# A change to a kernel

A Trainium2 kernel in Tile. Each change is traced through the code before it is run; then its result is given, and at the end why.

## The inputs

From the reference program:

~~~python
D_MODEL = 1024
BATCH = 1
SEQ = 256
DEPTH = 1
GRID_W = 64
CTX_LEN = 256
D_FOURIER = 512
F_GROUPS = 4
F_GROUP_DIM = D_FOURIER // F_GROUPS
D_RNN = 1024
RNN_HEADS = 8
RNN_BLOCK = D_RNN // RNN_HEADS
CONV_W = 4
CONV_LEFT = 2
LRU_C = 8.0
COL_R0 = D_FOURIER
COL_G0 = COL_R0 + D_RNN
COL_M0 = COL_G0 + D_RNN
D_IN = COL_M0 + 2 * D_MODEL
N_EXPERTS = 32
TOP_K = 4
D_EXPERT = 1024
SWIGLU_ALPHA = 1.702
SWIGLU_LIMIT = 7.0
MOE_BLOCK = 256
EPS = 1e-6
kernel_name = "hybrid_fnet_rglru_moe_dit_block"
_drawn_inputs = setup_inputs
def setup_inputs(seed: int = 0) -> dict:
    key = jax.random.key(seed)
    ks = jax.random.split(key, 32)
    f32 = jnp.float32
    nrm = lambda k, s, sc: jax.random.normal(k, s, f32) * sc
    u = jax.random.uniform(ks[16], (DEPTH, 2, D_RNN), f32, 0.9, 0.999)
    a0 = u ** (1.0 / LRU_C)
    lru_lambda = jnp.log(a0) - jnp.log1p(-a0)
    return {
        "x": nrm(ks[0], (BATCH, SEQ, D_MODEL), 1.0),
        "c": nrm(ks[1], (BATCH, D_MODEL), 1.0),
        "ctx": nrm(ks[2], (BATCH, CTX_LEN, D_MODEL), 1.0),
        "c_ctx": nrm(ks[3], (D_MODEL,), 1.0),
        "w_ada": nrm(ks[4], (DEPTH, D_MODEL, 6 * D_MODEL), 0.5 * D_MODEL ** -0.5),
        "b_ada": nrm(ks[5], (DEPTH, 6 * D_MODEL), 0.01),
        "norm1": 1.0 + nrm(ks[6], (DEPTH, D_MODEL), 0.02),
        "w_in": nrm(ks[7], (DEPTH, D_MODEL, D_IN), D_MODEL ** -0.5),
        "conv_w": nrm(ks[8], (DEPTH, CONV_W, D_RNN), CONV_W ** -0.5),
        "conv_b": nrm(ks[9], (DEPTH, D_RNN), 0.01),
        "gate_a_w": nrm(ks[10], (DEPTH, 2, RNN_HEADS, RNN_BLOCK, RNN_BLOCK), RNN_BLOCK ** -0.5),
        "gate_a_b": nrm(ks[11], (DEPTH, 2, D_RNN), 0.01),
        "gate_x_w": nrm(ks[12], (DEPTH, 2, RNN_HEADS, RNN_BLOCK, RNN_BLOCK), RNN_BLOCK ** -0.5),
        "gate_x_b": nrm(ks[13], (DEPTH, 2, D_RNN), 0.01),
        "lru_lambda": lru_lambda,
        "w_fourier": nrm(ks[14], (DEPTH, D_FOURIER, D_MODEL), D_FOURIER ** -0.5),
        "w_rnn": nrm(ks[15], (DEPTH, D_RNN, D_MODEL), D_RNN ** -0.5),
        "w_out": nrm(ks[17], (DEPTH, D_MODEL, D_MODEL), D_MODEL ** -0.5),
        "norm2": 1.0 + nrm(ks[18], (DEPTH, D_MODEL), 0.02),
        "w_router": nrm(ks[19], (DEPTH, D_MODEL, N_EXPERTS), D_MODEL ** -0.5),
        "b_router": nrm(ks[20], (DEPTH, N_EXPERTS), 0.01),
        "w_gu": nrm(ks[21], (DEPTH, N_EXPERTS, D_MODEL, 2 * D_EXPERT), D_MODEL ** -0.5),
        "b_gu": nrm(ks[22], (DEPTH, N_EXPERTS, 2 * D_EXPERT), 0.01),
        "w_down": nrm(ks[23], (DEPTH, N_EXPERTS, D_EXPERT, D_MODEL), D_EXPERT ** -0.5),
        "b_down": nrm(ks[24], (DEPTH, N_EXPERTS, D_MODEL), 0.01),
        "norm_f": 1.0 + nrm(ks[25], (D_MODEL,), 0.02),
    }
def setup_inputs(seed=0):
    import zlib
    import numpy as np
    out = dict(_drawn_inputs(seed))
    spreads = {}
    factors = {'norm1': 5.685,
     'conv_b': 3.313,
     'gate_a_b': 42.756,
     'gate_x_b': 33.135,
     'norm2': 13.02,
     'b_router': 31.158,
     'b_gu': 46.303,
     'b_down': 193.925,
     'norm_f': 22.294}
    for name, (base, spread) in spreads.items():
        noise = np.random.default_rng([zlib.crc32(name.encode()), seed]).standard_normal(out[name].shape)
        drawn = base * np.exp(spread * noise) if base else spread * noise
        out[name] = __import__('jax').numpy.asarray(drawn.astype(out[name].dtype))
    for name, factor in factors.items():
        out[name] = (out[name] * factor).astype(out[name].dtype)
    return out
~~~

## The kernel

This version passes the check below. Parts that the changes do not touch are left out, as marked.

~~~python
import math
from contextlib import ExitStack
import numpy as np
import concourse.bass as bass
import concourse.tile as tile
from concourse import mybir
from concourse._compat import with_exitstack
import concourse._compat as _compat
def _quiet(msg, *args, **kwargs):
    pass
_compat.warn_once_per_call_stack = _quiet
_compat.log.warn_once_per_call_stack = _quiet
F32 = mybir.dt.float32
F32R = mybir.dt.float32r
BF = mybir.dt.bfloat16
I32 = mybir.dt.int32
U32 = mybir.dt.uint32
AF = mybir.ActivationFunctionType
OP = mybir.AluOpType
AX = mybir.AxisListType
ET = mybir.EngineType
P = 128
T = 256
D = 1024
KD = D // P
DF = 512
NE = 32
TOPK = 4
FE = 1024
CAP = 64
SUB = 32
BOTH = 3 * SUB
EPS = 1e-6
ALPHA = 1.702
LIMIT = 7.0
SLOT = 2048
NSLOT = 19
NT2K = 8
CW = 256
LAST = NE
FIRST = 2
BIG = 3e38
LA = 4
WIDTH = 10
LAG = 0.0
ROOM = 3.59
SLACK = 1.55
SPARE = 0
ORDER = "a g0 a R1 a g1 four0 a a M0 four1 R2 g2 G3 G2 g3 a M4 G1 a R3 a g4 M1 g5 G0 M6 a M5 a f0 M2 a g6 g7 M7 M3 a f1 f2 r0 a f3 r1 a a r2 r3 o0 o1 a o2 o3"
KEEP = "179751691773701935118751"
BIAS = 8
HEAD = "ada0 R0 ada1 ada2 ada3 F0 ada4 F1 ada5 ada6 ada7"
STEPS = "p0 s0 l0 R0 p1 n0 s1 l1 p2 s2 l2 F0 p3 mR01 s3 mR02 l3 p4 mF02 F1 s4 mR03 mF03 l4 p5 mR04 s5 p6 mF14 l5 s6 p7 mF05 l6 mF15 s7 mR06 mF06 l7 mF07 mF17 mR07"
SPLIT = {"R0": "APVP", "F0": "VPVP", "F1": "APVP"}
WARM = 10
HEAD_END = 62.0
STEP = {"R": 5.85, "F": 2.95, "g": 2.85, "G": 2.95, "M": 2.95, "f": 2.95, "r": 2.95, "o": 2.95, "four": 2.0, "ada": 1.05}
def order_of(text):
    n = 0
    for w in text.split():
        if w == "a":
            yield "ada", n
            n += 1
        else:
            yield w.rstrip("0123456789"), int(w[-1])
S_C, S_CC, S_N1, S_N2, S_CW, S_CB, S_GA, S_GX, S_LAM, S_END = 0, 8, 16, 24, 32, 64, 72, 88, 104, 120
C_ID, C_UT, C_IO, C_END = 0, 128, 256, 512
B_CH, B_END = 512, 768
N_C = T // 2 + 1
@with_exitstack
def block_kernel(ctx: ExitStack, tc: tile.TileContext, x, cx, small, b_ada, w_ada0, w_ada, w_in, gate_w,
                 w_f, w_r, w_o, w_rt, b_rt, w_gu, b_gu, w_dn, b_dn, nf, c_a, c_b, out):
    nc = tc.nc
    V, S, G, PE = nc.vector, nc.scalar, nc.gpsimd, nc.tensor
    per = ctx.enter_context(tc.tile_pool(name="per", bufs=1))
    tmp = ctx.enter_context(tc.tile_pool(name="tmp", bufs=1))
    rng = ctx.enter_context(tc.tile_pool(name="rng", bufs=NSLOT))
    psp = ctx.enter_context(tc.tile_pool(name="psp", bufs=8, space=bass.MemoryType.PSUM))
    ctx.enter_context(tc.manual_schedule())
    def bank():
        return psp.tile([P, 512], F32, name="bank")
    def t2k(dt=F32):
        return tmp.tile([P, 512], dt, name="t2k", bufs=NT2K)
    def extra(name, shape=(P, 8 * 67)):
        return tmp.tile(list(shape), F32, name=name)
    def square_sum(src, acc):
        junk = tmp.tile([P, src.shape[-1]], BF, name="t2k", bufs=NT2K)
        S.activation(junk, src, AF.Square, accum_out=acc)
    now = [0.0]
    tf = {"A": 0.0, "V": 0.0, "P": 0.0, "D": 0.0}
    at = {}
    def book(e, cost, after=0.0):
        tf[e] = max(tf[e], now[0], after) + cost
        return tf[e]
    def least(after=0.0, **cost):
        return min(cost, key=lambda e: max(tf[e], now[0], after) + cost[e])
    free = [NSLOT]
    held = {}
    todo = []
    def slot(name, dt=F32):
        assert free[0] > 0, name
        free[0] -= 1
        t = rng.tile([P, SLOT], dt, name="slot")
        held[name] = t
        return t
    def drop(*names):
        for name in names:
            del held[name]
            free[0] += 1
    def load(name, src, a):
        t = slot(name)
        if a == 0:
            nc.sync.dma_start(out=t[:src.shape[0], :src.shape[1]], in_=src)
        else:
            nc.sync.dma_start(out=t.rearrange("p (a f) -> p a f", a=a) if a > 1 else t, in_=src)
        at[name] = book("D", 2.6, now[0] + 1.5) + 2.0
    def pump(keep=0):
        while todo and free[0] > keep:
            load(*todo.pop(0))
    def get(name, a):
        while name not in held:
            load(*todo.pop(0))
        return held[name].rearrange("p (a f) -> p a f", a=a)
# ... lines 124 to 155 left out
    sm = t2k()[:S_END, :P]
    nc.sync.dma_start(out=sm, in_=small)
    ca = per.tile([P, C_END], F32, name="ca")
    nc.sync.dma_start(out=ca, in_=c_a)
    ident = ca[:, C_ID:C_ID + P]
    before = ca[:, C_UT:C_UT + P]
    iota1 = ca[:, C_IO:C_IO + T]
    xs = per.tile([P, 2, D], F32, name="xs")
    hc = slot("hc").rearrange("p (t d) -> p t d", t=2)
    hx = slot("hx").rearrange("p (t d) -> p t d", t=2)
    for a, src in ((xs, x), (hc, cx)):
        for t in range(2):
            nc.sync.dma_start(out=a[:, t], in_=src[t * P:(t + 1) * P])
    b0 = t2k()[:2 * KD, :P]
    nc.sync.dma_start(out=b0, in_=b_ada[0:4].rearrange("a (b f) -> (a b) f", f=P))
    tf["D"] = 8.0
    pump(10)
    def ada_bias(g):
        b4 = t2k()[:4]
        nc.sync.dma_start(out=b4, in_=b_ada[4 * g:4 * g + 4])
        return b4
    def hilo(hi, lo, src, n, after=0.0):
        ca, cv = 0.2 + 0.00083 * n, 0.05 + 0.00074 * n
        if least(after, A=ca, V=cv) == "A":
# ... lines 180 to 185 left out
        if least(t, V=cv, P=cp + LAG) == "V":
# ... lines 187 to 190 left out
    def mm3(p, l, r, start, stop):
        PE.matmul(p, lhsT=l[0], rhs=r[0], start=start, stop=False, skip_group_check=True)
        PE.matmul(p, lhsT=l[0], rhs=r[1], start=False, stop=False, skip_group_check=True)
        PE.matmul(p, lhsT=l[1], rhs=r[0], start=False, stop=stop, skip_group_check=True)
    pt = bank()
    PE.transpose(pt[:, :S_END], sm, ident[:S_END, :S_END])
    smT = per.tile([P, S_END], F32, name="smT")
    V.tensor_copy(smT, pt[:, :S_END])
    sg = tmp.tile([P, 16], F32, name="sg")
    S.activation(sg, smT[:, S_C:S_C + 16], AF.Sigmoid)
    sil = tmp.tile([P, KD, 32], F32, name="ct")
# ... lines 202 to 204 left out
    def rstd_of(ss, n):
        v = tmp.tile([P, 4, 4], F32, name="rs", bufs=3)[:, :, :n]
        V.tensor_scalar(v[:, 0], ss, 0.25 / D, 0.25 * EPS, op0=OP.mult, op1=OP.add)
        S.activation(v[:, 1], v[:, 0], AF.Sqrt)
        V.reciprocal(v[:, 2], v[:, 1])
        for t in range(n):
            V.scalar_tensor_tensor(v[:, 3, t:t + 1], v[:, 2, t:t + 1], v[:, 0, t:t + 1], v[:, 1, t:t + 1],
                                   op0=OP.mult, op1=OP.add)
        V.reciprocal(v[:, 3], v[:, 3])
        return v[:, 3]
    lam = smT[:, S_LAM:S_END]
    sp = per.tile([P, 2, 16], F32, name="sp")
    lw = tmp.tile([P, 4, 16], F32, name="lw")
    def decay():
        G.tensor_scalar(lw[:, 0], lam, -1.0, None, op0=OP.mult)
        V.tensor_tensor(lw[:, 1], lam, lw[:, 0], op=OP.min)
        S.activation(lw[:, 1], lw[:, 1], AF.Exp)
        G.tensor_scalar(lw[:, 2], lw[:, 1], 2.0, None, op0=OP.add)
        V.reciprocal(lw[:, 2], lw[:, 2])
        G.tensor_mul(lw[:, 1], lw[:, 1], lw[:, 2])
        G.tensor_mul(lw[:, 2], lw[:, 1], lw[:, 1])
        G.tensor_scalar(lw[:, 3], lw[:, 2], 1.0 / 19, 1.0 / 17, op0=OP.mult, op1=OP.add)
        for j in (15, 13, 11, 9, 7, 5, 3, 1):
            G.tensor_mul(lw[:, 3], lw[:, 3], lw[:, 2])
            G.tensor_scalar(lw[:, 3], lw[:, 3], 1.0 / j, None, op0=OP.add)
        G.tensor_mul(lw[:, 3], lw[:, 3], lw[:, 1])
        G.tensor_scalar(lw[:, 3], lw[:, 3], 16.0, None, op0=OP.mult)
        G.tensor_scalar(lw[:, 0], lw[:, 0], 0.0, 8.0, op0=OP.max, op1=OP.mult)
        G.tensor_add(sp[:, 1], lw[:, 3], lw[:, 0])
        G.tensor_scalar(sp[:, 0], sp[:, 1], 0.5, None, op0=OP.mult)
        G.tensor_scalar(sp[:, 1], sp[:, 1], -1.0, None, op0=OP.mult)
    decay()
    ss = tmp.tile([P, 4], F32, name="ss", bufs=2)
    S.activation(sg[:, 0:1], sg[:, 0:1], AF.Sqrt)
    for i, src in enumerate((xs[:, 0], xs[:, 1], hc[:, 0], hc[:, 1])):
        if i % 2:
            V.scalar_tensor_tensor(hx[:, 1], src, 1.0, src, op0=OP.mult, op1=OP.mult, accum_out=ss[:, i:i + 1])
# ... lines 242 to 244 left out
    def normed(o):
        for t in range(2):
            S.activation(hx[:, t, o], xs[:, t, o], AF.Copy, scale=rs[:, t:t + 1])
        for t in range(2):
            V.tensor_scalar(hc[:, t, o], hc[:, t, o], rs[:, 2 + t:3 + t], None, op0=OP.mult)
    normed(slice(0, 2 * P))
    def ada_step(p, n, k):
        w = get(f"ada{n}", 4)
        for j in range(4):
            PE.matmul(p[32 * j:32 * j + 32], lhsT=sil[:, k, :], rhs=w[:, j], start=k == 0, stop=False,
                      skip_group_check=True)
        drop(f"ada{n}")
    def ada_end(p, b4, m):
        for j in range(4):
            PE.matmul(p[32 * j:32 * j + 32], lhsT=ident[0:4, j:j + 1].to_broadcast([4, 32]), rhs=b4,
                      start=False, stop=True, skip_group_check=True)
        S.activation(m, p, AF.Copy)
        return m
    def ada_cols(m):
        p = bank()
        for c in range(4):
            PE.transpose(p[:, c * P:(c + 1) * P], m[:, c * P:(c + 1) * P], ident)
        return p.rearrange("p (c v j r) -> p c v j r", c=4, v=2, j=2)
    def ada_row(m, j, dst, scale=1.0):
        p = bank()
        PE.matmul(p, lhsT=ident[:, 32 * j:32 * j + 1].to_broadcast([P, P]), rhs=m, start=True, stop=True)
        S.activation(dst, p, AF.Copy, scale=scale)
    sp_of, bk_of = {}, {}
    def split_half(it, j):
# ... lines 274 to 279 left out
        else:
            raw, key, last = get(f"{n}{c}", KD)[:, 4 * j:4 * j + 4], f"{n}{c}", j
        t = slot(f"{n}{c}s{j}", F32R).rearrange("p (s k f) -> p s k f", s=2, k=4)
        at[it, j] = hilo(t[:, 0], t[:, 1], raw, D, at.get(key, 0.0))
        if n == "f":
# ... lines 285 to 288 left out
    def hparts(k, i, o=0, n=T):
        return [h[:, k, o:o + n] for h in hT[i]]
    def pe_R(c, ks):
        if ks[0] == 0:
            bk_of["R", c] = [bank(), bank()]
        for k in ks:
            t = sp_of[("R", c), k // 4]
            for i in range(2):
                for a in range(2):
                    mm3(bk_of["R", c][i][:, a * T:(a + 1) * T], [t[:, s, k % 4, i * P:(i + 1) * P] for s in range(2)],
                        hparts(k, a), k == 0 and a == 0, k == KD - 1)
    def pe_w(it, j, acts):
        if j == 0:
            bk_of[it] = bank()
        t = sp_of[it, j]
        for k in range(4 * j, 4 * j + 4):
            for i in range(2):
                mm3(bk_of[it][:, i * T:(i + 1) * T], [t[:, s, k % 4, i * P:(i + 1) * P] for s in range(2)], acts(k),
                    k == 0 and i == 0, k == KD - 1)
    def pe_t(it, ks, acts):
        if ks[0] == 0:
            bk_of[it] = bank()
        for k in ks:
            t = sp_of[it, k // 4]
            for i in range(2):
                mm3(bk_of[it][:, i * T:(i + 1) * T], acts(k, i), [t[:, s, k % 4] for s in range(2)],
                    k == 0 and i == 0, k == KD - 1)
    def pe_f(it, j):
        if j == 0:
            bk_of[it] = bank()
        t = sp_of[it, 0]
        for g in range(4):
            mm3(bk_of[it][:, j * T:(j + 1) * T], [t[:, s, g, j * P:(j + 1) * P] for s in range(2)],
                [yTs[:, s, g] for s in range(2)], g == 0 and j == 0, g == 3)
    def two(p):
        return p.rearrange("p (a t) -> p a t", a=2)
    Z, U, A, L, GP, PG = {}, {}, {}, {}, {}, {}
    yl = None
    def tap(j, h):
        return smT[:, S_CW + j * KD + h:S_CW + j * KD + h + 1]
    def conv_z(c):
        ub = per.tile([P, 2, 512], F32, name="row")
        for i in range(2):
            h, p = 2 * c + i, bk_of["R", c][i]
            z = Z[h] = extra(f"b{h % 4}").rearrange("p (r l) -> p r l", r=8)
            U[h] = ub[:, i]
            S.activation(z[:, :, 2:66], p.rearrange("p (r l) -> p r l", r=8), AF.Copy)
# ... lines 336 to 342 left out
    def conv_u(h):
        e = V
        at["u", h] = book("V", 3.8, at["z", h])
        z, u = Z.pop(h), U[h]
        e.tensor_copy(z[:, 1:4, 0:2], z[:, 0:3, 64:66])
        e.tensor_copy(z[:, 0:3, 66:67], z[:, 1:4, 2:3])
        uu = u.rearrange("p (r l) -> p r l", r=8)
        e.tensor_scalar(uu, z[:, :, 0:64], tap(0, h), smT[:, S_CB + h:S_CB + h + 1], op0=OP.mult, op1=OP.add)
        for j in (1, 2, 3):
            e.scalar_tensor_tensor(uu, z[:, :, j:j + 64], tap(j, h), uu, op0=OP.mult, op1=OP.add)
    def gate_split(h):
        gw, us = [t2k(F32R), t2k(F32R)], [t2k(F32R), t2k(F32R)]
        key = f"gates{h // 4}"
        t = hilo(gw[0], gw[1], get(key, 4)[:, h % 4], 512, at[key])
        if h % 4 == 3:
            drop(key)
        at[("g", h), 0] = max(t, hilo(us[0], us[1], U[h], 512, at["u", h]))
        GP[h] = gw, us
    def pe_gates(h):
        gw, us = GP.pop(h)
        PG[h] = []
        for d in range(2):
            for i in range(2):
                p = bank()
                o = (2 * i + d) * P
                mm3(p, [g[:, o:o + P] for g in gw], us, True, True)
                PG[h].append(p)
    def lru_gates(h):
        if h % 2 == 0:
            L["a"] = slot(f"La{h}").rearrange("p (h d t) -> p h d t", h=2, d=2)
        A[h] = L["a"][:, h % 2]
        l = L[h] = slot(f"L{h}").rearrange("p (a d t) -> p a d t", a=2, d=2)
        for d in range(2):
            for i, s0 in ((0, S_GA), (1, S_GX)):
                c = s0 + d * KD + h
                S.activation(l[:, i, d], PG[h][2 * d + i], AF.Sigmoid, bias=smT[:, c:c + 1])
                t = book("A", 0.7 if d or i else 2.0)
            at["t", h] = book("P", 1.55, t)
            G.tensor_mul(l[:, 1, d], l[:, 1, d], U[h])
    def lru_decay(h):
        l = L[h]
        for d in range(2):
            c = d * KD + h
            S.activation(A[h][:, d], l[:, 0, d], AF.Exp, scale=sp[:, 1, c:c + 1])
            S.activation(l[:, 0, d], l[:, 0, d], AF.Tanh, scale=sp[:, 0, c:c + 1])
            at["d", h] = book("A", 1.45 if d or h % 2 else 2.7)
            V.scalar_tensor_tensor(l[:, 1, d], A[h][:, d], 1.0, l[:, 1, d], op0=OP.add, op1=OP.mult)
            at["b", h, d] = book("V", 1.06, at["d", h])
    def lru_sqrt(c):
        for h in (2 * c, 2 * c + 1):
            S.activation(L[h][:, 0], L[h][:, 0], AF.Sqrt)
            at["s", h] = book("A", 1.05 if h % 2 else 2.35)
    def lru_scan(h, d):
        l = L[h]
        V.tensor_mul(l[:, 0, d], l[:, 0, d], l[:, 1, d])
        a, b, y = A[h][:, d], l[:, 0, d], l[:, 1, d]
        if d == 0:
            V.tensor_tensor_scan(y, a, b, 0.0, op0=OP.mult, op1=OP.add)
        else:
            V.tensor_tensor_scan(y[:, T - 1::-1], a[:, T - 1::-1], b[:, T - 1::-1], 0.0, op0=OP.mult, op1=OP.add)
            V.tensor_tensor_scan(y[:, 2 * T - 1:T - 1:-1], a[:, 2 * T - 1:T - 1:-1], b[:, 2 * T - 1:T - 1:-1],
                                 y[:, 0:1], op0=OP.mult, op1=OP.add)
        at["sc", h, d] = book("V", 2.75 if d else 3.55, max(at["s", h], at["b", h, d]))
    def lru_out(h):
        nonlocal yl
        l = L[h]
        if yl is None:
            yl = slot("yl").rearrange("p (k t) -> p k t", k=KD)
        e, n, cost = (V, "V", 0.42) if least(V=0.42, P=1.1) == "V" else (G, "P", 1.1)
        at["y", h] = book(n, cost, at["sc", h, 1])
        e.tensor_add(yl[:, h], l[:, 1, 0, T:], l[:, 1, 1, T:])
        drop(f"L{h}")
        if h % 2:
            drop(f"La{h - 1}")
    az = []
    def fourier(i):
        nonlocal yTs
        if i == 0:
            for g in range(4):
# ... lines 422 to 432 left out
            return
        yTs = slot("yT", F32R).rearrange("p (s g t) -> p s g t", s=2, g=4)
        for g in range(4):
            if g % 2 == 0:
# ... lines 437 to 450 left out
        drop("ft")
    gl, yTs, ysp, ms = None, None, [], []
    mg, there = {}, set()
    def merge_slot(i):
        if i not in mg:
            mg[i] = slot(f"mg{i}").rearrange("p (k t) -> p k t", k=KD)
        return mg[i]
    n_gl = 0
    ft = zf = None
    units, pending = [], []
    def add(level, needs, engines, f, *args):
        units.append((level, len(at) + len(units), needs, engines, f, args))
        units.sort(key=lambda u: u[0])
    def slots_of(f):
        return 2 if f is ys_part and not ysp else 1 if f is lru_out and yl is None else 0
    def run_unit(force=False):
        for u in units:
            if all(k in at and (force or at[k] <= now[0] + SLACK) for k in u[2]) \
                    and (force or min(tf[e] for e in u[3]) < now[0] + ROOM and free[0] >= slots_of(u[4])):
                units.remove(u)
                u[4](*u[5])
                return True
        return False
    ada_p, ada_b = {}, {}
    g1b = None
    mod2 = per.tile([P, 2, KD], F32, name="mod2")
    wrt = tmp.tile([P, KD, NE], F32, name="gw")
    ss2 = tmp.tile([P, 2, 4], F32, name="ss2")
    pl = []
    def tokens(k, t):
        return hparts(k, 1, t * P, P)
    def x_half(k):
        return hparts(k, 1)
    def pre(it, j):
        n, c = it
        if n == "g":
            gate_split(c)
        elif n in w_of or n == "f":
            split_half(it, j)
    def mid(it, j):
# ... lines 491 to 497 left out
        elif n in "GM":
# ... lines 499 to 509 left out
        elif n == "ada":
# ... lines 511 to 515 left out
            if k == KD - 1:
                m = per.tile([P, 512], F32, name="m2") if g == 2 else t2k()
                ada_b[g] = ada_end(ada_p[g], ada_b[g], m)
                done_ada[g] = True
        if n == "f":
            if j:
                drop(f"f{c}s0")
        elif n in w_of:
            drop(f"{n}{c}s{j}")
    def ys_part(q):
        nonlocal ysp
        if not ysp:
            ysp = [slot(f"ys{s}", F32R).rearrange("p (k t) -> p k t", k=KD) for s in range(2)]
        o = slice(4 * q, 4 * q + 4)
        e, n, cost = (V, "V", 1.2) if least(V=1.2, P=2.3) == "V" else (G, "P", 2.3)
        e.tensor_mul(gl[:, o], gl[:, o], yl[:, o])
        at["ys", q] = hilo(ysp[0][:, o], ysp[1][:, o], gl[:, o], D, book(n, cost))
        if q:
            drop("gl", "yl")
    def post(it, j):
        nonlocal gl, ms, g1b, n_gl
        n, c = it
        banks[0] -= {"R": 2, "g": 4}.get(n, 1) * (j == 1 or n == "g") if n not in ("ada", "four") else n == "ada" and c % 8 == 7
# ... lines 539 to 545 left out
        elif n == "G" and j:
            if gl is None:
                gl = slot("gl").rearrange("p (k t) -> p k t", k=KD)
            V.tensor_copy(gl[:, 2 * c:2 * c + 2], two(bk_of[it]))
            book("V", 0.7)
# ... lines 551 to 592 left out
        elif n == "r" and j:
            if not ms:
                ms = [slot(f"ms{s}", F32R).rearrange("p (k t) -> p k t", k=KD) for s in range(2)]
            o = slice(2 * c, 2 * c + 2)
            V.scalar_tensor_tensor(mg[1][:, o], mg[1][:, o], 1.0, two(bk_of[it]), op0=OP.add, op1=OP.mult)
# ... lines 598 to 621 left out
    ones = per.tile([P, P], F32, name="ones")
    V.memset(ones, 1.0)
    lb = per.tile([P, NE], F32, name="lb")
    bt = per.tile([3 * NE, 2 * FE], BF, name="bt")
    sel = per.tile([3 * NE, NE], BF, name="sel")
    brt = per.tile([1, NE], F32, name="brt")
    iota0 = per.tile([P, NE], F32, name="iota0")
    V.tensor_scalar(iota0, iota1[:, :NE], -1.0, None, op0=OP.add)
    def bias_load():
        raw = slot("bias")
        at["bias"] = book("D", 2.5) + 2.0
        for g in range(3):
            nc.sync.dma_start(out=raw[g * NE:(g + 1) * NE], in_=b_gu)
        V.tensor_add(sel, ident[:3 * NE, :NE], ident[:3 * NE, NE:2 * NE])
        V.tensor_add(sel, sel, ident[:3 * NE, 2 * NE:3 * NE])
# ... lines 637 to 649 left out
    def router_tables():
        p = bank()
        for k in range(KD):
            PE.matmul(p[:, :NE], lhsT=mod2[:, 0, k:k + 1].to_broadcast([P, P]), rhs=wrt[:, k, :],
                      start=k == 0, stop=False)
        PE.matmul(p[:, :NE], lhsT=ones[0:1, :], rhs=brt, start=False, stop=True)
        V.tensor_copy(lb, p[:, :NE])
        V.tensor_mul(wrt, wrt, mod2[:, 1].unsqueeze(2).to_broadcast([P, KD, NE]))
    def residual(c, p):
        s = slice(c * CW, (c + 1) * CW)
        q = t2k()
        for t in range(2):
            V.tensor_mul(q[:, t * T:(t + 1) * T], p[:, t], g1b[c // 2][:, (c % 2) * CW:(c % 2 + 1) * CW])
            V.tensor_add(xs[:, t, s], xs[:, t, s], q[:, t * T:(t + 1) * T])
            square_sum(xs[:, t, s], ss2[:, t, c:c + 1])
    lq = {}
    def logits_t(c, engines="V"):
        q = lq[c] = t2k()
        n = 2 * T // len(engines)
        pT = [bank()[:, :n] for _ in engines]
        for i in range(4):
            t, o = i // 2, i * P
            PE.transpose(pT[o // n][:, o % n:o % n + P], xs[:, t, (2 * c + i % 2) * P:(2 * c + i % 2 + 1) * P], ident)
        for i, e in enumerate(engines):
            if e == "A":
                S.activation(q[:, i * n:(i + 1) * n], pT[i], AF.Copy)
            else:
                V.tensor_copy(q[:, i * n:(i + 1) * n], pT[i])
    def logits(c):
        if not pl:
            pl.extend([bank(), bank()])
        q = lq.pop(c)
        for t in range(2):
            for i in range(2):
                k = 2 * c + i
                PE.matmul(pl[t][:, :NE], lhsT=q[:, (2 * t + i) * P:(2 * t + i + 1) * P], rhs=wrt[:, k, :],
                          start=k == 0, stop=k == KD - 1)
    def small_tiles():
        return 4 * len(GP) + len(az) + 2 * (g1b is not None) + any(g not in (0, 2) and not done_ada[g] for g in ada_p)
    def may_pre(it):
        return it[0] != "g" or at.get(("u", it[1]), 1e9) <= now[0] + 1.0 and small_tiles() + 4 < NT2K
    done_ada = {1: False, 2: False}
    banks = [0]
    def banks_of(s):
        (n, c), j = s
        return {"R": 2, "g": 4, "four": 2}.get(n, 1) * (j == 0) if n != "ada" else (c % 8 == 0) + 2 * (c % 8 == 7)
# ... lines 696 to 709 left out
    sel2 = tmp.tile([P, 2], F32, name="sel2")
    V.tensor_reduce(sel2, ident.rearrange("p (j r) -> p r j", j=4)[:, :2], op=OP.add, axis=AX.X)
    mod = per.tile([P, 2, 2, KD], F32, name="mod")
    def warm(n):
        p = bank()
        for _ in range(n):
            PE.matmul(p[:, :P], lhsT=ident, rhs=ident, start=True, stop=True)
    bc = tmp.tile([P, 2 * KD], F32, name="bc")
    p = bank()
    PE.transpose(p[:, :2 * KD], b0, ident[:2 * KD, :2 * KD])
    V.tensor_copy(bc[:, :KD], p[:, :KD])
    V.tensor_scalar(bc[:, KD:], p[:, KD:2 * KD], 1.0, None, op0=OP.add)
    warm(WARM)
    def vectors(c):
# ... lines 724 to 735 left out
    def modulate(c):
        p, pk, m = hp[c]
        p = p[:, T:T + 4].rearrange("p (v r) -> p v r", v=2)
        for v in range(2):
            PE.matmul(p[:, v], lhsT=m[:, v * P:(v + 1) * P], rhs=sel2, start=True, stop=True)
        V.tensor_scalar(mod[:, :, 0, c], p[:, 0], bc[:, c:c + 1], None, op0=OP.add)
        V.tensor_scalar(mod[:, :, 1, c], p[:, 1], bc[:, KD + c:KD + c + 1], smT[:, S_N1 + c:S_N1 + c + 1],
                        op0=OP.add, op1=OP.mult)
# ... lines 744 to 749 left out
    def low(c):
        v = hp.pop(c)
        for a in range(2):
            V.tensor_sub(hT[a][1][:, c], v[:, a * T:(a + 1) * T], hT[a][0][:, c])
    hp = {}
    hT = []
    for j in range(2):
        hT.append([slot(f"hT{j}{s}", F32R).rearrange("p (k t) -> p k t", k=KD) for s in "hl"])
    heads = [(w[0], int(w[-1])) for w in SPLIT]
    n_of = dict.fromkeys(heads, 0)
    def head_mm(it, c):
        ks = range(n_of[it], c + 1)
        n_of[it] = c + 1
        if it[0] == "R":
            pe_R(it[1], ks)
        else:
            pe_t(it, ks, tokens)
    n_heads = len(heads)
    for w in STEPS.split():
# ... lines 769 to 780 left out
        else:
            raw = get(w, KD)
            for j in range(2):
                t = sp_of[(n, c), j] = slot(f"{w}s{j}", F32R).rearrange("p (s k f) -> p s k f", s=2, k=4)
                a, b = SPLIT[w][2 * j:2 * j + 2]
                if a == "A":
# ... lines 787 to 789 left out
                (V if b == "V" else G).tensor_sub(t[:, 1], raw[:, 4 * j:4 * j + 4], t[:, 0])
# ... lines 791 to 795 left out
    now[0] = HEAD_END
    ft = slot("ft")
    nc.sync.dma_start(out=ft[:, :B_END], in_=c_b)
    zf = ft[:, B_END:B_END + D].rearrange("p (t f) -> p t f", t=2)
    for it in heads:
# ... lines 801 to 803 left out
    banks[0] = 0
    nc.sync.dma_start(out=wrt, in_=w_rt.rearrange("(k p) e -> p k e", p=P))
    nc.sync.dma_start(out=brt, in_=b_rt)
    left = list(seq)
    made = set()
    def prepare(n, force=False):
        for s in left[:n]:
            if s not in made and (force or may_pre(s[0]) and free[0] > SPARE):
                assert s[0][0] != "g" or small_tiles() + 4 < NT2K, s
                pre(*s)
                made.add(s)
    def ripe(s):
        return (s in made or s[0][0] in ("four", "ada")) and all(at.get(k, 1e9) <= now[0] + SLACK for k in needs(*s))
# ... lines 817 to 858 left out
    g2b = per.tile([P, D], F32, name="row")
# ... lines 860 to 866 left out
    lg = per.tile([P, 2, NE + TOPK], F32, name="lg")
    G.memset(lg[:, :, NE:], -BIG)
    v8 = per.tile([P, 2, 8], F32, name="v8")
    mr = per.tile([P, 2, NE + TOPK], F32, name="mr")
    msk = per.tile([P, 2, NE], F32, name="msk")
    wts = per.tile([P, 2, NE], F32, name="wts")
    pos = per.tile([P, 2, NE], F32, name="pos")
    ex = per.tile([P, 2, 4], F32, name="ex")
    sq = tmp.tile([P, 2], F32, name="sq")
    V.tensor_reduce(sq, ss2, op=OP.add, axis=AX.X)
# ... lines 877 to 883 left out
        V.max(out=v8[:, t], in_=lg[:, t, :NE])
    V.memset(v8[:, :, TOPK:], -BIG)
    for t in range(2):
        V.match_replace(out=mr[:, t], in_to_replace=v8[:, t], in_values=lg[:, t], imm_value=BIG)
    V.tensor_scalar(msk, mr[:, :, :NE], BIG, None, op0=OP.is_equal)
    PE.matmul(p[:, :NE], lhsT=before, rhs=msk[:, 0], start=True, stop=True)
    PE.matmul(p[:, NE:2 * NE], lhsT=before, rhs=msk[:, 1], start=True, stop=False)
# ... lines 891 to 894 left out
    cnt = per.tile([1, NE], I32, name="cnt")
    def col(a, t, e):
        return a[:, t, e:e + 1] if e != "x" else cols[:, (2 if a is wts else 0) + t:(2 if a is wts else 0) + t + 1]
    def pick(parts):
        gm = tmp.tile([P, 2, 3 * CAP], F32, name="gm")[:, :, :sum(n for _, _, n in parts)]
        o = 0
        for e, s0, n in parts:
            for t in range(2):
                V.tensor_scalar(gm[:, t, o:o + n], iota1[:, s0:s0 + n], col(pos, t, e), rs2[:, t:t + 1],
                                op0=OP.is_equal, op1=OP.mult)
            o += n
        return gm
    def gather(gm, tiles):
        n = gm.shape[-1]
        w = min(n, P)
        m = 4 if n <= P else 2
        per_tile = 512 // w
        xT = [tiles[k // per_tile][:, k % per_tile * w:(k % per_tile + 1) * w] for k in range(KD)]
        xM = [tiles[-1][:, k * CAP:(k + 1) * CAP] for k in range(KD)]
        ps = [bank() for _ in range(KD // m)]
        for k in range(KD):
            p = ps[k // m][:, k % m * n:(k % m + 1) * n]
            for t in range(2):
                PE.matmul(p, lhsT=xs[:, t, k * P:(k + 1) * P], rhs=gm[:, t], start=t == 0, stop=t == 1)
        for k in range(KD):
            p = ps[k // m][:, k % m * n:(k % m + 1) * n]
            for o, c in ((xT[k], slice(0, w)), (xM[k], slice(w, n)))[:1 if n <= P else 2]:
                if k % 2:
                    S.activation(o, p[:, c], AF.Identity, bias=mod2[:, 0, k:k + 1], scale=mod2[:, 1, k:k + 1])
                else:
                    V.tensor_scalar(o, p[:, c], mod2[:, 1, k:k + 1], mod2[:, 0, k:k + 1], op0=OP.mult, op1=OP.add)
        return xT, xM
    def one_of(e):
        return sel[:, e:e + 1] if e != "x" else selx
    def gate_up(e, ps, xT, ks):
        for k in ks:
            wt = held[f"gu{e}.{k}"]
            for i, p in enumerate(ps):
                for j in range(2):
                    PE.matmul(p[j * CAP:(j + 1) * CAP], lhsT=xT[k],
                              rhs=wt[:, i * FE + j * 512:i * FE + (j + 1) * 512], start=k == 0, stop=False,
                              skip_group_check=True)
    def gate_bias(e, ps):
        for i, p in enumerate(ps):
            for j in range(2):
                PE.matmul(p[j * CAP:(j + 1) * CAP], lhsT=one_of(e).to_broadcast([3 * NE, CAP]),
                          rhs=bt[:, i * FE + j * 512:i * FE + (j + 1) * 512], start=False, stop=True,
                          skip_group_check=True)
    def up32(e, xT):
        p = bank()
        for k in range(KD):
            wt = held[f"gu{e}.{k}"]
            for j in range(4):
                PE.matmul(p[j * SUB:(j + 1) * SUB], lhsT=xT[k], rhs=wt[:, j * 512:(j + 1) * 512], start=k == 0,
                          stop=False, skip_group_check=True)
        for j in range(4):
            PE.matmul(p[j * SUB:(j + 1) * SUB], lhsT=one_of(e).to_broadcast([3 * NE, SUB]),
                      rhs=bt[:, j * 512:(j + 1) * 512], start=False, stop=True, skip_group_check=True)
        return [p[:CAP], p[CAP:]]
    def swiglu(ps, g, s, u):
        V.tensor_scalar(g, ps[0], LIMIT, None, op0=OP.min)
        S.activation(s, g, AF.Sigmoid, scale=ALPHA)
        V.tensor_scalar(u, ps[1], LIMIT, -LIMIT, op0=OP.min, op1=OP.max)
        V.scalar_tensor_tensor(g, u, 1.0, g, op0=OP.add, op1=OP.mult)
        V.tensor_mul(g, g, s)
        return g
    def act_t(g, aT, r=0):
        n = g.shape[0]
        p = bank()
        for c in range(4):
            PE.transpose(p[:, c * n:(c + 1) * n], g[:, c * P:(c + 1) * P], ident[r:r + n, r:r + n])
        V.tensor_copy(aT[:, :4 * n], p[:, :4 * n])
        return aT
    def down(e, aT, n):
        m = P // n
        w = D // m
        p = bank()
        for k in range(KD):
            wt = held[f"dn{e}.{k // 2}"]
            j, c = divmod(k, 4)
            o = (2 * c + j) * n
            for h in range(m):
                PE.matmul(p[h * n:(h + 1) * n, :w], lhsT=aT[:, o:o + n],
                          rhs=wt[:, (k % 2) * D + h * w:(k % 2) * D + (h + 1) * w],
                          start=k == 0, stop=k == KD - 1, skip_group_check=True)
        return p[:, :w]
    def spread(gw, e, s0, n):
        for t in range(2):
            V.tensor_scalar(gw[t], iota1[:, s0:s0 + n], col(pos, t, e), col(wts, t, e),
                            op0=OP.is_equal, op1=OP.mult)
    def comb(gw, ct):
        p = bank()
        for t in range(2):
            PE.transpose(p[:gw.shape[-1], t * P:(t + 1) * P], gw[:, t], ident)
        V.tensor_copy(ct, p[:gw.shape[-1], :T])
        return ct
    def rows_of(p, y, o):
        for j in range(4):
            V.tensor_mul(y[j // 2][o:o + SUB, j % 2 * 256:(j % 2 + 1) * 256], p[j * SUB:(j + 1) * SUB],
                         g2b[j * SUB:(j + 1) * SUB, j * 256:(j + 1) * 256])
    def block_x(s0, work):
        b = [extra(f"b{i}")[:, :512] for i in range(4)]
        x, _ = gather(pick([("x", s0, CAP)]), [b[0]])
        ps = [bank(), bank()]
        gate_up("x", ps, x, range(KD))
        gate_bias("x", ps)
        g = swiglu(ps, work[:, :512], b[2], b[3])
        gwx = tmp.tile([P, 2, P], F32, name="gwx")[:, :, :CAP]
        ct = tmp.tile([P, T], F32, name="ctx")[:CAP]
        spread([gwx[:, t] for t in range(2)], "x", s0, CAP)
        aT = act_t(g, b[0])
        comb(gwx, ct)
        p = down("x", aT, CAP)
        for j in range(2):
            V.tensor_mul(b[2 + j][:CAP], p[j * CAP:(j + 1) * CAP], g2b[j * CAP:(j + 1) * CAP, j * 512:(j + 1) * 512])
        for t in range(2):
            for h in range(2):
                PE.matmul(acc[t][h], lhsT=ct[:, t * P:(t + 1) * P], rhs=b[2 + h][:CAP], start=False, stop=False,
                          skip_group_check=True)
    gm = pick([(0, 0, CAP), (1, 0, CAP)])
    V.tensor_copy(cnt, pc[0:1, :NE])
    xT, xM = gather(gm, [t2k(), t2k()])
    for t in range(2):
        V.tensor_scalar(ex[:, t, 0:1], v8[:, t, 0:1], -1.0, None, op0=OP.mult)
        S.activation(wts[:, t], lg[:, t, :NE], AF.Exp, bias=ex[:, t, 0:1])
        V.scalar_tensor_tensor(wts[:, t], wts[:, t], 1.0, msk[:, t], op0=OP.mult, op1=OP.mult, accum_out=ex[:, t, 1:2])
        V.reciprocal(ex[:, t, 2:3], ex[:, t, 1:2])
        V.tensor_scalar(wts[:, t], wts[:, t], ex[:, t, 2:3], None, op0=OP.mult)
    acc = [[bank() for _ in range(2)] for _ in range(2)]
    def add_start(bd):
        wT = t2k()
        V.tensor_mul(bd, bd, g2b[:NE])
        p = bank()
        for t in range(2):
            PE.transpose(p[:NE, t * P:(t + 1) * P], wts[:, t], ident)
        V.tensor_copy(wT[:NE, :T], p[:NE, :T])
        for t in range(2):
            for j in range(2):
                s = slice(j * 512, (j + 1) * 512)
                PE.matmul(acc[t][j], lhsT=wT[:NE, t * P:(t + 1) * P], rhs=bd[:, s], start=False, stop=False,
                          skip_group_check=True)
                PE.matmul(acc[t][j], lhsT=ident, rhs=xs[:, t, s], start=False, stop=False, skip_group_check=True)
        drop("bd")
    _, counts = nc.values_load_multi_w_load_instructions(
        cnt, engines=[ET.PE, ET.Activation, ET.DVE],
        skip_runtime_bounds_check_because="a count of tokens, from 0 to 256 by construction")
    base = per.tile([P, NE], F32, name="base")
    posx = per.tile([P, 2, NE], F32, name="posx")
    more = per.tile([1, NE + 1], I32, name="more")
    lw2 = tmp.tile([NE, 4], F32, name="lw2")
    def leftover():
        p = bank()
        for t in range(2):
            PE.matmul(p[:NE, 0:1], lhsT=msk[:, t], rhs=ones[:, 0:1], start=t == 0, stop=t == 1)
        V.memset(base, float(BOTH))
        V.memset(base[:, :FIRST], float(CAP))
        PE.transpose(p[:NE, 1:2], base[0:1], ident[0:1, 0:1])
        V.tensor_copy(lw2[:, 3:4], p[:NE, 1:2])
        V.tensor_tensor(lw2[:, 0:1], p[:NE, 0:1], lw2[:, 3:4], op=OP.is_gt)
        for t in range(2):
            V.tensor_sub(posx[:, t], pos[:, t], base)
        p = bank()
        PE.matmul(p[:NE, 0:1], lhsT=before[:NE, :NE], rhs=lw2[:, 0:1], start=True, stop=True)
        PE.matmul(p[:NE, 1:2], lhsT=before[:NE, :NE], rhs=ones[:NE, 0:1], start=True, stop=True)
        V.tensor_copy(lw2[:, 1:3], p[:NE, 0:2])
        s2 = tmp.tile([NE, NE], F32, name="s2")
        V.tensor_scalar(s2, iota0[:NE], lw2[:, 1:2], lw2[:, 0:1], op0=OP.is_equal, op1=OP.mult)
        p = bank()
        PE.matmul(p[0:1, :NE], lhsT=lw2[:, 2:3], rhs=s2, start=True, stop=True)
        PE.matmul(p[0:1, NE:NE + 1], lhsT=lw2[:, 0:1], rhs=ones[:NE, 0:1], start=True, stop=True)
        V.tensor_copy(more, p[0:1, :NE + 1])
    cols = selx = nfb = n_more = None
    def last_slots():
        nonlocal cols, selx, nfb
        nfb = slot("nfb")[:, :D]
        nc.sync.dma_start(out=nfb, in_=bass.AP(tensor=nf.tensor, offset=nf.offset, ap=[[0, P], [1, D]]))
        with tc.If(n_more > 0):
            with tc.For_i(0, n_more) as i:
                e = nc.values_load(more[0:1, bass.ds(i, 1)], min_val=0, max_val=NE - 1,
                                   skip_runtime_bounds_check_because="the index of an expert by construction")
                for k in range(KD):
                    t = held[f"gux.{k}"] = rng.tile([P, SLOT], F32, name="slot")
                    nc.sync.dma_start(out=t, in_=w_gu[bass.ds(e * D + k * P, P), :])
                for k in range(KD // 2):
                    t = held[f"dnx.{k}"] = rng.tile([P, SLOT], F32, name="slot")
                    nc.sync.dma_start(out=t.rearrange("p (a f) -> p a f", a=2),
                                      in_=w_dn[bass.ds(e * FE + 2 * k * P, 2 * P), :].rearrange("(a p) f -> p a f", p=P))
                cols = tmp.tile([P, 4], F32, name="cols")
                for t in range(2):
                    V.tensor_copy(cols[:, t:t + 1], posx[:, t, bass.ds(e, 1)])
                    V.tensor_copy(cols[:, 2 + t:3 + t], wts[:, t, bass.ds(e, 1)])
                work = rng.tile([P, SLOT], F32, name="slot")
                selx = tmp.tile([3 * NE, 1], BF, name="selx")
                V.tensor_copy(selx, sel[:, bass.ds(e, 1)])
                for s0 in (0, CAP, 2 * CAP):
                    block_x(s0, work)
    def add_rows(ct, y, start=False, stop=False):
        for t in range(2):
            for j in range(2):
                PE.matmul(acc[t][j], lhsT=ct[:, t * P:(t + 1) * P], rhs=y[j], start=start, stop=stop,
                          skip_group_check=True)
    yx = [extra(n)[:, :512] for n in ("b2", "b3")]
    for y in yx:
        G.memset(y, 0.0)
    gwx = tmp.tile([P, 2, P], F32, name="gwx")
    G.memset(gwx, 0.0)
    def third_down(e, g):
        b = t2k()
        gw3, ct3 = b[:, :2 * CAP].rearrange("p (t c) -> p t c", t=2), b[:CAP, 256:]
        for t in range(2):
            V.tensor_scalar(gw3[:, t].rearrange("p (h c) -> p h c", h=2),
                            iota1[:, 2 * SUB:3 * SUB].unsqueeze(1).to_broadcast([P, 2, SUB]), col(pos, t, e),
                            col(wts, t, e), op0=OP.is_equal, op1=OP.mult)
        aT = act_t(g[CAP:], t2k(), CAP)
        comb(gw3, ct3)
        rs = [slice(j * SUB, (j + 1) * SUB) for j in range(2)]
        rows_of(down(e, aT, SUB), [g[r] for r in rs], 0)
        for t in range(2):
            for j in range(2):
                PE.matmul(acc[t][j], lhsT=ct3[rs[j], t * P:(t + 1) * P], rhs=g[rs[j]], start=False, stop=False,
                          skip_group_check=True)
    b1 = extra("b1")[:CAP, :512]
    G.memset(b1, 0.0)
    g_of, aT_of = {}, {}
    def loaded(name):
        pump()
        while name not in held:
            load(*todo.pop(0))
    def up(e):
        loaded(f"gu{e}.{KD - 1}")
        xs_of = [q[:, e % 2 * CAP:(e % 2 + 1) * CAP] for q in xT]
        g = g_of[e] = t2k()
        if e < FIRST:
            ps = [bank(), bank()]
            for k in range(KD):
                gate_up(e, ps, xs_of, [k])
                drop(f"gu{e}.{k}")
                pump()
            gate_bias(e, ps)
            swiglu(ps, g, t2k(), t2k())
            return
        swiglu(up32(e, [q[:, :SUB] for q in xs_of]), g[:CAP], t2k()[:CAP], t2k()[:CAP])
        with tc.If(counts[e] > SUB):
            swiglu(up32(e, [q[:, SUB:] for q in xs_of]), b1, t2k()[:CAP], t2k()[:CAP])
        with tc.If(counts[e] > 2 * SUB):
            swiglu(up32(e, [q[:, e % 2 * SUB:(e % 2 + 1) * SUB] for q in xM]), g[CAP:], t2k()[CAP:], t2k()[CAP:])
        for k in range(KD):
            drop(f"gu{e}.{k}")
        pump()
    def turn(e):
        p = bank()
        aT = aT_of[e] = t2k()
        if e < FIRST:
            parts = [(g_of[e], P)]
        else:
            parts = [(g_of[e][:CAP], CAP), (b1, CAP)]
        for i, (g, n) in enumerate(parts):
            for c in range(4):
                o = i * 256 + c * n
                PE.transpose(p[:, o:o + n], g[:, c * P:(c + 1) * P], ident[:n, :n])
        S.activation(aT, p, AF.Copy)
    up(0)
    turn(0)
    for e in range(LAST):
        i, final = (e - FIRST) % 4, e >= LAST - 2
        more_x = e % 2 == 0 and e + 2 < LAST
        if more_x:
            gm = pick([(e + 2, 0, CAP), (e + 3, 0, CAP), (e + 2, CAP, SUB), (e + 3, CAP, SUB)])
        if e < FIRST:
            if e == 0:
                gw = tmp.tile([P, 2, P], F32, name="gw")
            spread([gw[:, t, e * CAP:(e + 1) * CAP] for t in range(2)], e, 0, CAP)
        else:
            if i == 0:
                gw = tmp.tile([P, 2, P], F32, name="gw")
                if e > FIRST:
                    gwx = tmp.tile([P, 2, P], F32, name="gwx")
            spread([gw[:, t, i * SUB:(i + 1) * SUB] for t in range(2)], e, 0, SUB)
            if final:
                spread([gw[:, t, (i + 2) * SUB:(i + 3) * SUB] for t in range(2)], e, SUB, SUB)
            else:
                spread([gwx[:, t, i * SUB:(i + 1) * SUB] for t in range(2)], e, SUB, SUB)
        if e + 1 < LAST:
            up(e + 1)
        if more_x:
            xT, xM = gather(gm, [t2k(), t2k(), t2k()])
        loaded(f"dn{e}.{KD // 2 - 1}")
        aT = aT_of.pop(e)
        if e == 3:
            leftover()
        if e == 5:
            add_start(held["bd"][:NE, :D])
        if e == 6:
            n_more = nc.values_load(more[0:1, NE:NE + 1], min_val=0, max_val=NE,
                                    skip_runtime_bounds_check_because="a count of experts by construction")
        if e < FIRST:
            if e == 0:
                yp = [per.tile([P, 512], F32, name="m2"), extra("b0")[:, :512]]
            else:
                ct = comb(gw, tmp.tile([P, T], F32, name="ct"))
            p = down(e, aT, CAP)
            for j in range(2):
                r = slice(j * CAP, (j + 1) * CAP)
                V.tensor_mul(yp[j][e * CAP:(e + 1) * CAP], p[r], g2b[r, j * 512:(j + 1) * 512])
        else:
            if i == 0:
                add_rows(ct, yp, start=e == FIRST)
                if e > FIRST:
                    add_rows(ctx4, yx)
                yp = yx if final else [per.tile([P, 512], F32, name="m2"), extra("b0")[:, :512]]
            if i == 3 or e == LAST - 1:
                ct = comb(gw, tmp.tile([P, T], F32, name="ct"))
                if i == 3:
                    ctx4 = comb(gwx, tmp.tile([P, T], F32, name="ctx"))
            rows_of(down(e, aT, SUB), yp, i * SUB)
            with tc.If(counts[e] > SUB):
                rows_of(down(e, aT[:, 256:], SUB), yx, (i + 2 if final else i) * SUB)
            with tc.If(counts[e] > 2 * SUB):
                third_down(e, g_of[e])
        del g_of[e]
        for k in range(KD // 2):
            drop(f"dn{e}.{k}")
        if e + 1 < LAST:
            turn(e + 1)
    add_rows(ct, yx, stop=True)
    last_slots()
    ss3 = tmp.tile([P, 4], F32, name="ss", bufs=2)
    S.activation(ss2[:, 0, 0:1], ss2[:, 0, 0:1], AF.Sqrt)
    parts = [(t, j, slice(j * 512, (j + 1) * 512)) for t in range(2) for j in range(2)]
    for t, j, s in parts:
        square_sum(acc[t][j], ss3[:, 2 * t + j:2 * t + j + 1])
        if (t, j) != (1, 1):
            V.tensor_mul(xs[:, t, s], acc[t][j], nfb[:, s])
    s2 = tmp.tile([P, 2], F32, name="sq")
    V.tensor_reduce(s2, ss3.rearrange("p (t j) -> p t j", t=2), op=OP.add, axis=AX.X)
    rs3 = rstd_of(s2, 2)
    for t, j, s in parts:
        r = rs3[:, t:t + 1]
        if (t, j) == (1, 1):
            V.scalar_tensor_tensor(xs[:, t, s], acc[t][j], r, nfb[:, s], op0=OP.mult, op1=OP.mult)
        elif j == 0:
            S.activation(xs[:, t, s], xs[:, t, s], AF.Copy, scale=r)
        else:
            V.tensor_scalar(xs[:, t, s], xs[:, t, s], r, None, op0=OP.mult)
        nc.sync.dma_start(out=out[t * P:(t + 1) * P, s], in_=xs[:, t, s])
def _constants():
    ca = np.zeros((P, C_END), np.float32)
    ca[:, C_ID:C_ID + P] = np.eye(P)
    ca[:, C_UT:C_UT + P] = np.triu(np.ones((P, P)), 1)
    ca[:, C_IO:C_IO + T] = np.arange(1, T + 1)[None, :]
    l, k = np.meshgrid(np.arange(T), np.arange(T), indexing="ij")
    th = 2 * np.pi * ((l * k) % T) / T
    dft = np.concatenate([np.cos(th)[:, :N_C], np.sin(th)[:, 1:T // 2]], 1).reshape(2, P, T).transpose(1, 0, 2)
    l, k = np.meshgrid(np.arange(P), np.arange(P), indexing="ij")
    th = 2 * np.pi * ((l * k) % P) / P
    s = 1.0 / math.sqrt(T * P)
    cb = np.concatenate([dft.reshape(P, 2 * T), s * np.cos(th), -s * np.sin(th)], 1).astype(np.float32)
    return ca, cb
def _tiles(w, c):
    k, n = w.shape[0] // P, w.shape[1] // c
    return w.reshape(k, P, n, c).transpose(2, 1, 0, 3).reshape(n, P, k * c)
def _layout(inputs):
    a = {k: np.asarray(v) for k, v in inputs.items()}
    rows = [a[n].reshape(-1, P) for n in ("c", "c_ctx", "norm1", "norm2", "conv_w", "conv_b", "gate_a_b",
                                         "gate_x_b", "lru_lambda")]
    ca, cb = _constants()
    gates = np.stack([a[n].reshape(2, 2, 4, P, P) for n in ("gate_a_w", "gate_x_w")])
    r = {
        "x": a["x"].reshape(T, D),
        "ctx": a["ctx"].reshape(T, D),
        "small": np.concatenate(rows, 0),
        "b_ada": a["b_ada"].reshape(12, 512),
        "w_ada0": a["w_ada"].reshape(KD, P, 6, KD, P)[:, :, :2].transpose(3, 1, 0, 2, 4).reshape(KD, P, SLOT),
        "w_ada": a["w_ada"].reshape(KD, P, 3, SLOT)[:, :, 1:].transpose(2, 0, 1, 3),
        "w_in": _tiles(a["w_in"].reshape(D, -1), CW),
        "gate_w": gates.transpose(2, 4, 3, 0, 1, 5).reshape(2, P, SLOT),
        "w_fourier": _tiles(a["w_fourier"].reshape(DF, D), 512),
        "w_rnn": _tiles(a["w_rnn"].reshape(D, D), CW),
        "w_out": _tiles(a["w_out"].reshape(D, D), CW),
        "w_router": a["w_router"].reshape(D, NE),
        "b_router": a["b_router"].reshape(1, NE),
        "w_gu": a["w_gu"].reshape(NE * D, 2 * FE),
        "b_gu": a["b_gu"].reshape(NE, 2 * FE),
        "w_down": a["w_down"].reshape(NE * FE, D),
        "b_down": a["b_down"].reshape(NE, D),
        "norm_f": a["norm_f"].reshape(D),
        "const_a": ca,
        "const_b": cb,
    }
    return {k: np.ascontiguousarray(v) for k, v in r.items()}
def kernel(**inputs):
    import concourse.bacc as _bacc
    from concourse.bass_utils import run_bass_kernel_spmd as _run
    arrays = {f"in_{k}": v for k, v in _layout(inputs).items()}
    nc = _bacc.Bacc("TRN2", target_bir_lowering=False, num_devices=1)
    args = [nc.dram_tensor(k, v.shape, mybir.dt.from_np(v.dtype), kind="ExternalInput").ap()
            for k, v in arrays.items()]
    args.append(nc.dram_tensor("out_0", (T, D), F32, kind="ExternalOutput").ap())
    with tile.TileContext(nc) as tc:
        block_kernel(tc, *args)
    r = _run(nc, [arrays], core_ids=[0])
    return r.results[0]["out_0"].reshape(1, T, D)
~~~

## The check

Each version is built for the chip and then run in the instruction-level simulator with its race detector on. The run must end, and the outputs must be finite and agree with the reference within bounds. A version can fail by a data race, a semaphore race, a deadlock, NaN or inf, wrong values, a read of memory that it has not written, or a refusal by the build. The simulator fills memory that was never written with NaN and refuses most reads of bytes that still belong to an earlier tile. Tile gives a tile its slot at its first write; tiles of one tag take their slots in the order in which the code first writes them, while other ready work may be reordered; a deadlock over slots is found when the kernel is built. The race detector takes semaphore waits and drains, with what follows from them, as order. Queue order serves between TensorE's matmuls and transposes, except in the row-tile case below; on another engine it does not order a compute instruction's write after an earlier compute instruction's read, whatever the distance. It also counts as data races, when nothing orders them, two engines on one PSUM bank and 32-partition quadrant, reads included; two matmuls from different row tiles of one tiling mode into one bank and quadrant; and two Pool instructions in which different Q7 cores both read or both write the same 16 partitions, the cores being counted from each operand's start partition. A wait on an engine's compute instruction covers its earlier compute instructions. Most reads of SBUF or PSUM bytes last written under another tensor's name are refused, padding included.

## Change 1, to the kernel above

~~~diff
--- before.py
+++ after.py
@@ -1065,9 +1065,7 @@
         V.tensor_copy(more, p[0:1, :NE + 1])
     cols = selx = nfb = n_more = None
     def last_slots():
-        nonlocal cols, selx, nfb
-        nfb = slot("nfb")[:, :D]
-        nc.sync.dma_start(out=nfb, in_=bass.AP(tensor=nf.tensor, offset=nf.offset, ap=[[0, P], [1, D]]))
+        nonlocal cols, selx
         with tc.If(n_more > 0):
             with tc.For_i(0, n_more) as i:
                 e = nc.values_load(more[0:1, bass.ds(i, 1)], min_val=0, max_val=NE - 1,
@@ -1207,6 +1205,11 @@
                 if i == 3:
                     ctx4 = comb(gwx, tmp.tile([P, T], F32, name="ctx"))
             rows_of(down(e, aT, SUB), yp, i * SUB)
+            if e == LAST - 2:
+                turn(LAST - 1)
+            elif final:
+                nfb = slot("nfb")[:, :D]
+                nc.sync.dma_start(out=nfb, in_=bass.AP(tensor=nf.tensor, offset=nf.offset, ap=[[0, P], [1, D]]))
             with tc.If(counts[e] > SUB):
                 rows_of(down(e, aT[:, 256:], SUB), yx, (i + 2 if final else i) * SUB)
             with tc.If(counts[e] > 2 * SUB):
@@ -1214,28 +1217,26 @@
         del g_of[e]
         for k in range(KD // 2):
             drop(f"dn{e}.{k}")
-        if e + 1 < LAST:
+        if e < LAST - 2:
             turn(e + 1)
+    last_slots()
     add_rows(ct, yx, stop=True)
-    last_slots()
     ss3 = tmp.tile([P, 4], F32, name="ss", bufs=2)
     S.activation(ss2[:, 0, 0:1], ss2[:, 0, 0:1], AF.Sqrt)
     parts = [(t, j, slice(j * 512, (j + 1) * 512)) for t in range(2) for j in range(2)]
     for t, j, s in parts:
         square_sum(acc[t][j], ss3[:, 2 * t + j:2 * t + j + 1])
-        if (t, j) != (1, 1):
+        if t == 0:
             V.tensor_mul(xs[:, t, s], acc[t][j], nfb[:, s])
     s2 = tmp.tile([P, 2], F32, name="sq")
     V.tensor_reduce(s2, ss3.rearrange("p (t j) -> p t j", t=2), op=OP.add, axis=AX.X)
     rs3 = rstd_of(s2, 2)
     for t, j, s in parts:
         r = rs3[:, t:t + 1]
-        if (t, j) == (1, 1):
+        if t:
             V.scalar_tensor_tensor(xs[:, t, s], acc[t][j], r, nfb[:, s], op0=OP.mult, op1=OP.mult)
-        elif j == 0:
+        else:
             S.activation(xs[:, t, s], xs[:, t, s], AF.Copy, scale=r)
-        else:
-            V.tensor_scalar(xs[:, t, s], xs[:, t, s], r, None, op0=OP.mult)
         nc.sync.dma_start(out=out[t * P:(t + 1) * P, s], in_=xs[:, t, s])
 def _constants():
     ca = np.zeros((P, C_END), np.float32)
~~~

### Trace

1. The hunks in the diff's order.
   - `last_slots`: loses `slot("nfb")`, its DMA and the name in `nonlocal`. Touches pool `rng`, tag `slot`.
   - Expert loop: after `rows_of(down(e, aT, SUB), yp, i * SUB)`, e = 30 calls `turn(31)` (one PSUM bank, one `t2k` tile, reads `g_of[31]` and `b1`). At e = 31 `nfb` is taken and loaded.
   - Loop end: `if e < LAST - 2` keeps the old `turn(e + 1)` for e up to 29.
   - After the loop: `last_slots()` now precedes `add_rows(ct, yx, stop=True)`. Touches `acc` (four banks), tags `b0` to `b3`, `gm`, `gwx`, `ctx` and the ring.
   - Tail: for t = 1 both halves now go through `V.scalar_tensor_tensor` from `acc`; the `V.tensor_scalar` branch disappears.

2. `nfb` scope. `cols = selx = nfb = n_more = None` stands in the body of `block_kernel`, and the new assignment stands in that same body, so no `nonlocal` is needed. At e = 31 the branch `elif final` is reached because `final` is `e >= 30` and e = 30 took the first branch. The full `[P, D]` slice is written by the broadcast DMA before `V.tensor_mul(xs..., nfb[:, s])` reads it under the same tile.

3. Ring room for `nfb`. Are 19 slots enough? At e = 31 the weights `dn31` hold four, and nothing later is left in the expert sequence except whatever the unseen lines keep. Inside `last_slots` the loop takes 8 + 4 + 1 = 13, and with `nfb` that is 14, the same total as before the change. The readers of `dn31` all come earlier in the code than the loop. No shortage appears in the printed lines.

4. `turn(31)` moved up. `up(31)` runs at e = 30 under `if e + 1 < LAST: up(e + 1)`, earlier than `rows_of`, so `g_of[31]` and `b1` are written. `b1` also keeps the zeros from `G.memset(b1, 0.0)` or an earlier expert's rows when the `If` is not taken. Does `turn(31)` overwrite what the e = 30 conditionals still need? They read `aT` (already popped from `aT_of`), `g_of[30]` and the `dn30` weights. `turn(31)` writes a new `t2k` tile and a new bank only, and it reads `b1`, which no later expert writes.

5. `t2k` room at that point, eight slots. After `up(31)` the live ones are `g_of[30]`, `aT` of 30 and `g_of[31]`; the `xT`/`xM` tiles from the gather at e = 28 had their last reads in `up(31)`. `turn(31)` makes four, and `third_down(30)` adds two, giving six. PSUM: `acc` holds four of eight banks; `turn` takes one, `down` one, and `third_down` takes a bank each for `act_t`, `comb` and `down`, each released after its copy. The earlier `p` of `down` is read by `rows_of` before `turn`. This fits.

6. The tail. For t = 1, `xs[:, 1, s]` is no longer pre-multiplied and is written once as `acc * r * nfb`; for t = 0 it is `acc * nfb` then a ScalarE scale by `r`. Both halves give the same mathematical value as before. `V.scalar_tensor_tensor` has one PSUM tensor input and one SBUF tensor input, within the Vector engine's limit of one PSUM tensor input. `square_sum` reads the finished `acc`, after `stop=True`.

7. The order of `last_slots()` and `add_rows`. Is accumulation itself harmed? `block_x` adds with `start=False, stop=False`, and the final group adds with `start=False`; the `start=True` came at e = 2. Addition commutes, and the Trainium skill's PSUM page says that `last_mm` acts like an ordinary accumulating matmul. So the values in `acc` would be right.

8. What else does `add_rows(ct, yx, stop=True)` read? `ct` is the tile of tag `ct` made at e = 31 by `comb(gw, tmp.tile([P, T], F32, name="ct"))`. `block_x` uses tag `ctx`, whose previous tile `ctx4` was last read by `add_rows(ctx4, yx)` at e = 30, and `gwx`, last read by `comb` at e = 29. Those are behind. `b0` was the second half of `yp`, last read by `add_rows(ct, yp)` at e = 30, where `yp = yx if final` replaces it. `b1` is last read in `turn(31)`. These four tags are clear.

9. `yx` remains. It was made by `yx = [extra(n)[:, :512] for n in ("b2", "b3")]`, and `extra` is `tmp.tile(list(shape), F32, name=name)` in the pool `tmp` with `bufs=1`. Tags `b2` and `b3` thus own one slot each. `block_x` opens with `b = [extra(f"b{i}")[:, :512] for i in range(4)]`, so `b[2]` and `b[3]` are new tiles of exactly those tags. Their first writes are in `swiglu(ps, work[:, :512], b[2], b[3])`: `S.activation(s, ...)` for `b2` and `V.tensor_scalar(u, ...)` for `b3`.

10. When do the slots come free? A tile's release depends on all its accessors. For `yx` the accessors now include the matmuls of `add_rows(ct, yx, stop=True)`, whose `rhs=y[j]` stands after `last_slots()`. In the old order that reader preceded the `If`, so the release could precede the new first write. Now the first write of the new `b2` needs the release of the old `b2`, and that release needs a matmul written after the whole conditional loop.

11. Can reordering break the cycle? The conditional is scheduled as one unit; instructions outside it cannot be interleaved inside. The late `add_rows` would have to move ahead of the whole unit. Yet both write `acc[t][j]`: `block_x` ends with `PE.matmul(acc[t][h], ...)`, and the late matmuls write the same banks, a tracked write-after-write, so they stay behind the loop. The kernel also enters `tc.manual_schedule()`, which offers no printed means to hoist them.

12. Does a run with `n_more` equal to 0 escape? The body is built whether or not it executes, so the slot demand inside the loop exists at build time. The cycle is: new `b2` waits for release of `yx`, release waits for the final `add_rows`, and that waits for the loop holding the new `b2`. The same cycle exists for `b3`.

13. Weighing. The moved `turn`, the early `nfb` load and the altered tail all close on printed lines. The slot cycle over `b2` and `b3` is independent of data and timing and arises while the kernel is built, before any read could return wrong bytes. The forecast is a deadlock over slots, found at build.

Verdict before the run: it deadlocks (chance of passing: 4 in 100).

### Result

The version deadlocked.

~~~text
DeadlockException: Deadlock detected!
Tile b2_13511 (needed by I-13457, BassTileConditionalBlock from kernel.py::1069) is waiting for a slot of tag 'b2' (without tag= or offset=, a tile's tag is its name) of pool 'tmp' (bufs=1); all of that tag's slots are held by b2_3202.
If the tiles on a line above must be live at the same time, raise bufs= for their tag or give some of them another tag.
  line 1294, in kernel: with tile.TileContext(nc) as tc:
~~~

## Trying a fix

Steps 9 to 13 found it. The held b2_3202 is the first half of `yx`; the waiting b2_13511 is `b[2]` of `block_x`, in the conditional block I-13457 that `last_slots()` opens at line 1069, ahead of the `add_rows(ct, yx, stop=True)` which frees it. The repair must give `block_x` other bytes for both halves. Its `work` tile has 2048 columns, of which only 512 are used, so the new order can stay.

~~~diff
--- before.py
+++ after.py
@@ -994,5 +994,5 @@
                          g2b[j * SUB:(j + 1) * SUB, j * 256:(j + 1) * 256])
     def block_x(s0, work):
-        b = [extra(f"b{i}")[:, :512] for i in range(4)]
+        b = [extra("b0")[:, :512]] + [work[:, i * 512:(i + 1) * 512] for i in range(1, 4)]
         x, _ = gather(pick([("x", s0, CAP)]), [b[0]])
         ps = [bank(), bank()]
~~~

The loop no longer asks for tags `b2` and `b3`, so `yx` may live until the final `add_rows`. Its ring demand stays 13 tiles, 14 with `nfb`, of 19. The slices of `work` are disjoint: columns 0 to 511 for `g`, 1024 to 2047 for `b[2]` and `b[3]`. Reuse across the three calls now rests on dependencies within one tile. Tags `b0`, `gm`, `gwx` and `ctx` have their last readers earlier. A hidden fault of the moved `turn` remains the main risk. Chance of passing: 86 in 100.

The patched version passed the check.

The pass confirms the cure: `block_x` no longer needs the slots of `yx`, and all of the change stays. Nothing is given up but separate tiles for the block's operands. "The repair must give `block_x` other bytes" is too strong: `add_rows(ct, yx, stop=True)` put back ahead of `last_slots()` would also break the cycle. The run does not test `b3` alone, and the patched version was not run on a chip.

## Why change 1 failed

The rule that decides the case comes from the message and the code: a conditional block cannot start while the only slot of a tag it needs is held by a tile with a reader behind that block. The late matmuls must follow the block because both write `acc` on TensorE, where queue order keeps them behind it. Before the change, `add_rows` preceded `last_slots()`, so the last reader of `yx` stood ahead of the block.

On a chip. The build stops while the instructions are being ordered, so no program exists and nothing reaches a chip.

The trace in hindsight. The forecast was right. Steps 9, 10 and 12 decided it. Step 11 reaches the right end: the two writes of `acc` are two TensorE accesses to one PSUM bank, which get queue order only, and that order keeps the late matmuls behind the block. The counts of steps 3 and 5 hold on the printed lines: 8 + 4 + 1 = 13 ring slots in the loop, 14 with `nfb`; four `t2k` tiles after `turn(31)` and at most six with `third_down(30)`.

Step 3 rests partly on left-out lines ("except whatever the unseen lines keep"), and the remark on `manual_schedule` in step 11 is an inference. The patched version keeps the moved `turn`, the early `nfb` load, the new tail and the new order of `last_slots()`. Its pass settles the doubt of step 3, since slots are settled when the kernel is built, and bears out step 7 as far as the check's inputs reach; it does not test the remark on `manual_schedule`.

To carry over. When a reader of a long-lived tile is moved behind a conditional block, check every tile first written inside the block for a tag whose free slots are too few for the block while the earlier tile holds its own (here bufs=1 and none free), and whether the moved reader must itself follow the block.
